# A change to a kernel

A Trainium2 kernel in raw Bass. Each change is traced through the code before it is run; then its result is given, and at the end why.

## The inputs

From the reference program:

~~~python
D_MODEL = 1024
BATCH = 1
SEQ = 512
DEPTH = 1
HEAD_DIM = 64
ROPE_DIM = HEAD_DIM // 4
ROPE_THETA = 500000.0
NORM_EPS = 1e-6
D_FF = 2816
NSA_HEADS = 8
NSA_KV_GROUPS = 2
NSA_HPG = NSA_HEADS // NSA_KV_GROUPS
CMP_BLOCK = 32
CMP_STRIDE = 16
CMP_HIDDEN = 2 * HEAD_DIM
SLC_BLOCK = 64
SLC_TOPN = 16
WIN = 512
Q_BLOCK = 128
FORCE = 1e9
DIL_PAIRS = ((128, 1), (512, 4), (2048, 16))
DIL_GROUPS = len(DIL_PAIRS)
DIL_HEADS = 4
DIL_BLOCK = 128
NSA_Q = NSA_HEADS * HEAD_DIM
NSA_KV = NSA_KV_GROUPS * HEAD_DIM
DIL_W = DIL_HEADS * HEAD_DIM
IN_SIZES = (NSA_Q, 6 * NSA_KV, 3 * NSA_HEADS, 3 * DIL_GROUPS * DIL_W, 2 * D_MODEL)
N_IN = sum(IN_SIZES)
NEG = -1e30
kernel_name = "hybrid_nsa_dilated_macaron_block"
_drawn_inputs = setup_inputs
def setup_inputs(seed: int = 0) -> dict:
    key = jax.random.key(seed)
    ks = jax.random.split(key, 20)
    f32 = jnp.float32
    def w(k, shape, fan_in):
        return jax.random.normal(k, shape, f32) * fan_in ** -0.5
    def gain(k, shape):
        return 1.0 + 0.02 * jax.random.normal(k, shape, f32)
    x = jax.random.normal(ks[0], (BATCH, SEQ, D_MODEL), f32)
    offset = jax.random.randint(ks[1], (BATCH, 1), 0, 4096, dtype=jnp.int32)
    positions = (offset + jnp.arange(SEQ, dtype=jnp.int32)[None, :]).astype(jnp.int32)
    return {
        "x": x,
        "positions": positions,
        "norm_ffn1": gain(ks[2], (DEPTH, D_MODEL)),
        "ffn1_w_in": w(ks[3], (DEPTH, D_MODEL, 2 * D_FF), D_MODEL),
        "ffn1_w_out": w(ks[4], (DEPTH, D_FF, D_MODEL), D_FF),
        "norm_mix": gain(ks[5], (DEPTH, D_MODEL)),
        "w_in": w(ks[6], (DEPTH, D_MODEL, N_IN), D_MODEL),
        "cmp_pos": 0.02 * jax.random.normal(ks[7], (DEPTH, 2, CMP_BLOCK, HEAD_DIM), f32),
        "cmp_w1": w(ks[8], (DEPTH, 2, CMP_BLOCK * HEAD_DIM, CMP_HIDDEN), CMP_BLOCK * HEAD_DIM),
        "cmp_w2": w(ks[9], (DEPTH, 2, CMP_HIDDEN, HEAD_DIM), CMP_HIDDEN),
        "w_branch_nsa": w(ks[10], (DEPTH, NSA_Q, D_MODEL), NSA_Q),
        "w_branch_dil": w(ks[11], (DEPTH, DIL_W, D_MODEL), DIL_W),
        "w_out": w(ks[12], (DEPTH, D_MODEL, D_MODEL), D_MODEL),
        "norm_ffn2": gain(ks[13], (DEPTH, D_MODEL)),
        "ffn2_w_in": w(ks[14], (DEPTH, D_MODEL, 2 * D_FF), D_MODEL),
        "ffn2_w_out": w(ks[15], (DEPTH, D_FF, D_MODEL), D_FF),
        "norm_final": gain(ks[16], (D_MODEL,)),
    }
def setup_inputs(seed=0):
    import zlib
    import numpy as np
    out = dict(_drawn_inputs(seed))
    spreads = {}
    factors = {'norm_ffn1': 6.455,
     'norm_mix': 8.0,
     'cmp_pos': 37.616,
     'norm_ffn2': 18.692,
     'norm_final': 8.163}
    for name, (base, spread) in spreads.items():
        noise = np.random.default_rng([zlib.crc32(name.encode()), seed]).standard_normal(out[name].shape)
        drawn = base * np.exp(spread * noise) if base else spread * noise
        out[name] = __import__('jax').numpy.asarray(drawn.astype(out[name].dtype))
    for name, factor in factors.items():
        out[name] = (out[name] * factor).astype(out[name].dtype)
    return out
~~~

## The kernel

This version passes the check below. Parts that the changes do not touch are left out, as marked.

~~~python
from contextlib import ExitStack
import numpy as np
import concourse.bass as bass
from concourse import mybir
ALU = mybir.AluOpType
ACT = mybir.ActivationFunctionType
AX = mybir.AxisListType
F32 = mybir.dt.float32
F32R = mybir.dt.float32r
BF16 = mybir.dt.bfloat16
I32 = mybir.dt.int32
P = 128
T = 512
D = 1024
FF = 2816
TT = T // P
KD = D // P
# ... lines 18 to 65 left out
def build(nc, x, positions, norm_ffn1, ffn1_w_in, ffn1_w_out, norm_mix, w_in, cmp_pos, cmp_w1, cmp_w2,
# ... lines 67 to 69 left out
    with outer:
        def sem(name):
            return outer.enter_context(nc.semaphore(name))
        def sb(name, shape, dt=F32, scope=outer):
            return scope.enter_context(nc.sbuf_tensor(name, shape, dt))
# ... lines 75 to 101 left out
        with ExitStack() as scope:
            x_nat = sb("x_nat", [P, TT, D], F32, scope)
# ... lines 104 to 125 left out
        y_parts = [(slots[10 + c], slots[i]) for c, i in enumerate((3, 7, 8, 9, 16, 17))]
        merged = [(slots[18 + m], slots[i]) for m, i in enumerate((0, 1, 2, 4, 5, 6, 26, 27))]
# ... lines 128 to 134 left out
        ps = outer.enter_context(nc.psum_tensor("ps", [P, 8, T], F32))
# ... lines 136 to 139 left out
        def columns(cols, c):
            MU.append((c * len(cols) * KD, [((i * KD * c, KD, c), win[:, :, at:at + c])
                                            for i, at in enumerate(cols)], True))
            return len(MU) - 1
        U_CTOK = columns([KCOL, KCOL + P], P)
        U_K = columns([KCOL + 2 * P, KCOL + 4 * P], P)
        MU.append((KD * VCOL, [((0, KD, VCOL), win[:, :, at:at + c], 0, to)
# ... lines 147 to 150 left out
        for u in range(2):
            MU.append((SLOT, [((i * KD * P, KD, P), wq[:, :, g, (2 * u + i) * DH:(2 * u + i + 1) * DH], 0, g * DH)
                              for i in range(2) for g in range(2)], True))
            U_Q.append(len(MU) - 1)
        U_VD = [columns([DCOL + 2 * DW + g * 256, DCOL + 2 * DW + g * 256 + P], P) for g in range(3)]
        def heads_swapped(cols):
            MU.append((SLOT, [((i * KD * P, KD, P), win[:, :, at + (DH - to):at + (DH - to) + DH], 0, to)
                              for i, at in enumerate(cols) for to in (0, DH)], True))
            return len(MU) - 1
        U_QK = [[(heads_swapped if g else lambda cols: columns(cols, P))(
# ... lines 161 to 164 left out
        def gate_unit(m):
            if m < KD:
                U_GM[m] = columns([MCOL + m * P, MCOL + D + m * P], P)
        gate_unit(0)
        gate_unit(1)
        for mm in range(KD // 2):
            gate_unit(2 * mm + 2)
            cs = slice(mm * 256, mm * 256 + 256)
            MU.append((6 * 256, [((0, 4, 256), nsa_w[0][:, :, cs], 0), ((0, 4, 256), nsa_w[1][:, :, cs], DH),
# ... lines 174 to 178 left out
        for mm in range(KD // 2):
            cs = slice(mm * 256, mm * 256 + 256)
            MU.append((SLOT, [((h * 1024, 4, 256), wo[:, 4 * h:4 * h + 4, cs]) for h in range(2)], True))
            U_WO.append(len(MU) - 1)
        FU = FT + 2 * KD
        MIX0 = FU
        FFN2 = MIX0 + len(MU)
# ... lines 186 to 188 left out
        for j in range(N_UNITS):
            n = len(MU[j - MIX0][1]) if MIX0 <= j < FFN2 else 2
            total[j % 2] += 16 * n
            landed_at.append(total[j % 2])
        landed = [sem("weights_landed_0"), sem("weights_landed_1")]
        hi_ready = sem("weight_hi_ready")
        lo_ready = sem("weight_lo_ready")
        part_landed = [sem(f"first_unit_part_landed_{h}") for h in range(3)]
        part_hi = sem("first_unit_part_hi_ready")
        part_lo = sem("first_unit_part_lo_ready")
        gate_hi = sem("second_unit_gate_hi_ready")
        gate_lo = sem("second_unit_gate_lo_ready")
        gain_landed = sem("first_gain_landed")
        more_gains = sem("other_gains_in_psum")
        cleared = sem("warm_up_operands_cleared")
        w1_landed = sem("cmp_w1_landed")
# ... lines 205 to 211 stand in the diff
        small_landed = sem("mixer_constants_landed")
        tokens_landed = sem("shifted_tokens_landed")
        out_landed = sem("out_landed")
        xt_psum = sem("x_transposed_in_psum")
        x_new = sem("residual_ready")
        g_hi = sem("xg_hi_ready")
        g_lo = sem("xg_lo_ready")
        sq_ready = sem("square_ready")
        acc_done = sem("squares_added")
        col_psum = sem("mean_square_in_psum")
        var_ready = sem("variance_ready")
# ... lines 223 to 229 left out
        ffn_sems = [{n: sem(f"ffn{i}_{n}") for n in
# ... lines 231 to 245 left out
        cmp_ready = sem("cmp_kv_ready")
# ... lines 247 to 271 left out
        ITEMS = []
        for hh in range(HPG):
            ITEMS.append(("cmp", hh))
            ITEMS += [("nsa", hh, i, qts) for qts in ((0, 1), (2,), (3,)) for i in range(2)]
        N_NSA = len(ITEMS)
        PER_HH = N_NSA // HPG
        for hp in range(2):
            for r in range(CLS):
                ITEMS += [("dil", hp, hl, r) for hl in range(2)]
        def spans(qts):
            ends = [0]
            for qt in qts:
                ends.append(ends[-1] + (qt + 1) * P)
            return [(qt, ends[j], (qt + 1) * P) for j, qt in enumerate(qts)]
        def width_of_item(it):
            return sum(w for _, _, w in spans(it[3]))
# ... lines 288 to 294 left out
        CH = [("t", U_CTOK, 0, "tok0"), ("t", U_CTOK, 1, "tok1"), ("t", U_K, 0, "ks"), ("t", U_K, 1, "kw")]
        CH += [("n", U_V, tt, "v") for tt in range(TT)]
        CH += [("t", U_Q[u], i, f"q{2 * u + i}") for u in range(2) for i in range(2)]
        N_CH1 = len(CH)
        CH += [("n", U_VD[g], tt, f"vd{g}") for g in range(3) for tt in range(TT)]
        CH += [("t", U_QK[0][g], i, f"{'qk'[i]}d0{g}") for g in range(3) for i in range(2)]
        N_CH2 = len(CH)
        CH += [("t", U_QK[1][g], i, f"{'qk'[i]}d1{g}") for g in range(3) for i in range(2)]
        N_CH3 = len(CH)
        CH += [("t", U_GM[m], i, f"gm{2 * m + i}") for m in range(2) for i in range(2)]
# ... lines 305 to 309 left out
        ROPED = [c for c, ch in enumerate(CH) if ch[3] in roped_slot]
        last_chunk = {}
        for c, ch in enumerate(CH):
            last_chunk[ch[1]] = c
        def final_view(tt):
            return w_raw[:, tt // 2, (tt % 2) * D:(tt % 2) * D + D]
# ... lines 316 to 319 left out
        def release(j):
            if j < MIX0:
# ... lines 322 to 324 left out
            u = j - MIX0
            if u in last_chunk:
                return proj_psum, last_chunk[u] + 1
            for m, unit in U_GM.items():
                if u == unit:
                    return gm_psum, m - 1
            for m2, unit in U_BR.items():
                if u == unit:
                    return br_psum, 2 * m2 + 2
            return wo_psum, 2 * U_WO.index(u) + 2
        def width_of(j):
            if MIX0 <= j < FFN2:
                return MU[j - MIX0][0]
            return SLOT if j - (FFN2 if j >= FFN2 else 0) < FT else HALF * P
        def ends_unit(c):
            return last_chunk[CH[c][1]] == c
        def chunks(a, b):
            return [("chunk", c) for c in range(a, b)]
        N_PRE = N_CH1 + 1
        C_V, C_Q = 4, 8
        STEPS = [("first_chunks",), ("chunk", 2, (0, KD // 2)), ("rstd",), ("chunk", 2, (KD // 2, KD)),
                 ("chunk", 3, (0, KD // 2)), ("row",), ("chunk", 3, (KD // 2, KD))]
        STEPS += chunks(C_V, C_Q + 1) + [("gates",), ("chunk", C_Q + 1), ("chunk", C_Q + 2), ("hidden",), ("chunk", C_Q + 3),
                                         ("hidden_t",), ("chunk", N_CH1, (0, KD // 2)), ("cmp_kv",),
                                         ("chunk", N_CH1, (KD // 2, KD)), ("read_rest",), ("attend", 0, len(ITEMS))]
        def pieces_of(c):
            k = KD // 2 if CH[c][0] == "n" else KD // 4
            return [(c, at, at + k) for at in range(0, KD, k)]
        PIECES = [piece for c in range(N_PRE, len(CH)) for piece in pieces_of(c)]
        N_QKV = sum(c < N_CH3 for c, _, _ in PIECES)
        QKV_STEPS, LAST_STEP = N_NSA + 2, len(ITEMS) - 2
        FILL, done = {}, 0
        for n in range(-1, len(ITEMS)):
            if done == len(PIECES):
                break
            goal = (N_QKV * (n + 1) / QKV_STEPS if n < QKV_STEPS else
                    N_QKV + (len(PIECES) - N_QKV) * (n + 1 - QKV_STEPS) / (LAST_STEP - QKV_STEPS))
            count = 2 if n == -1 else min(4, max(1, round(goal - done)))
            took = [piece for piece in PIECES[done:done + count] if piece[0] == PIECES[done][0]]
            FILL[n] = (took[0][0], (took[0][1], took[-1][2]))
            done += len(took)
        def filled(n):
            c, part = FILL.get(n, (0, (0, 0)))
            return c if part[1] == KD else None
        def fill_of(c):
            return [n for n, (cc, _) in FILL.items() if cc == c]
# ... lines 371 to 376 stand in the diff
            return name[1] == "d" and (name[0] == "q" or name[3] != "0")
        def bank_of(c):
            return 7 if c >= N_PRE else 5 if c == N_CH1 else c % 4
        def wo_bank(m):
            return m % 2 + (4 if m >= 4 else 0)
        def probs_t_of(n):
            if n < N_NSA:
                return probs_t[:, n % 2, :]
            return (probs_t[:, 0, :], probs_t[:, 1, :],
                    v_stage[:, :, :].rearrange("p t c -> p (t c)"))[(n - N_NSA) % 3]
        def wait_probs_t_free(eng, n):
            if n - N_NSA == 2:
                for tt in range(TT):
                    eng.wait_ge(class_landed[tt], 16 * CLS * 2)
            elif n - N_NSA > 2:
                eng.wait_ge(pv_psum, n - 2)
            elif n >= 2:
                eng.wait_ge(pv_psum, n - 1)
# ... lines 395 to 401 left out
        def load(sp, j, s, pieces):
            for piece in pieces:
# ... lines 404 to 409 left out
                sp.dma_start(dst, src).then_inc(landed[s], 16)
        def sync_ffn(sp, base, wi, wd, before=None):
            wi, wd = ktiles(wi[0]), ktiles(wd[0])
            k0 = base
            def up(i, s, wait):
                f = 2 * i + s
                if wait:
                    sp.wait_ge(lo_ready, k0 + f - 1)
                load(sp, None, (base + s) % 2,
                     [((0, KD, P), wi[:, :, bass.ds(f * P, P)]), ((KD * P, KD, P), wi[:, :, bass.ds(f * P + FF, P)])])
            if before:
                before()
            for s in range(1 if before else 0, 2):
                up(0, s, base > 0)
            with sp.Fori(1, FT // 2) as i:
                for s in range(2):
                    up(i, s, True)
            with sp.Fori(0, KD) as m:
                for s in range(2):
                    sp.wait_ge(lo_ready, k0 + FT + 2 * m + s - 1)
# ... lines 430 to 438 stand in the diff
            wi = ktiles(ffn1_w_in[0])
            for i in range(2):
                eng.dma_start(first_part(w_raw, h)[:, i],
                              wi[:, 2 * h:2 * h + 2, i * FF:i * FF + P]).then_inc(part_landed[h] if h < 3 else landed[0], 16)
        def second_gate(t):
            return t[:, 1, 0:KD * P]
        def x_bank(m):
# ... lines 446 to 457 stand in the diff
                sp.wait_ge(lo_ready, j - 1)
                load(sp, j, j % 2, pieces)
                if u == U_Q[0]:
                    sp.wait_ge(proj_read, 2)
                    for kv in range(2):
                        for par in range(2):
                            for g in range(2):
                                sp.dma_start(pool[par * DH:par * DH + DH, 12 + 2 * kv + g, 0:T - par],
                                             pool[g * DH:g * DH + DH, 10 + kv, par:T]).then_inc(tokens_landed, 16)
            sync_ffn(sp, FFN2, ffn2_w_in, ffn2_w_out)
            ov = out[0].rearrange("(t p) d -> p t d", p=P)
            for tt in range(TT):
                sp.wait_ge(fin_act, tt + 1)
                sp.wait_ge(fin_dve, tt + 1)
                sp.dma_start(ov[:, tt, :], final_view(tt)).then_inc(out_landed, 16)
            sp.wait_ge(out_landed, 16 * TT)
# ... lines 474 to 484 left out
        def pool_rope(pl, c):
            r = ROPED.index(c)
            x = pool[:, slot_of[CH[c][3]], :]
            pl.wait_ge(proj_read, c + 1)
            if r:
                pl.wait_ge(rope_done, r)
            for at in (0, DH):
                for i, j in ((0, 8), (8, 0)):
                    pl.dma_start(tmp_a[at + i:at + i + 8, :], x[at + j:at + j + 8, :]).then_inc(swap_landed, 16)
            nc.gpsimd.tensor_tensor(tmp_b[:, :], x, cos_t[:, :], ALU.mult).then_inc(cos_ready, 1)
            pl.wait_ge(swap_landed, 64 * (r + 1))
            nc.gpsimd.tensor_tensor(tmp_a[:, :], tmp_a[:, :], sin_t[:, :], ALU.mult).then_inc(sin_ready, 1)
            pl.wait_ge(cos_ready, r + 1)
            pl.wait_ge(sin_ready, r + 1)
            out_, a, b = pool[:, roped_slot[CH[c][3]], :], tmp_a[:, :], tmp_b[:, :]
            if roped_by_class(CH[c][3]):
                out_ = out_.rearrange("p (r i) -> p i r", r=CLS)
                a, b = (t.rearrange("p (i r) -> p i r", r=CLS) for t in (a, b))
            nc.gpsimd.tensor_tensor(out_, a, b, ALU.add).then_inc(rope_done, 1)
        def pool_values_by_class(pl, c):
            _, _, tt, name = CH[c]
            pl.wait_ge(proj_read, c + 1)
            n = P // CLS
            for r in range(CLS):
                pl.dma_start(v_dil[tt * n:tt * n + n, r, int(name[2]), :],
                             v_stage[r:P:CLS, tt, :]).then_inc(class_landed[tt], 16)
        @block.gpsimd
        def _(pl):
# ... lines 513 to 519 stand in the diff
            pl.dma_start(mask[:, :], masks).then_inc(small_landed, 16)
            for kv, dst in enumerate(cmp_w1_tiles):
                pl.dma_start(dst, cmp_w1[0, kv].rearrange("(j q) h -> q j h", q=P)).then_inc(w1_landed, 16)
            pl.dma_start(w2[:, :, :], cmp_w2[0].rearrange("v h d -> h v d")).then_inc(small_landed, 16)
            nc.gpsimd.memset(k_cmp[:, :], 0.0)
            nc.gpsimd.memset(probs_t[:, :, :], 0.0).then_inc(padded, 1)
            for c in range(len(CH)):
                if c in ROPED:
                    pool_rope(pl, c)
                elif by_class(CH[c][3]):
                    pool_values_by_class(pl, c)
            pool_squares(pl, 2)
            pool_squares(pl, 3)
# ... lines 533 to 553 left out
        def act_token_squares(act, tt):
            if tt:
                act.wait_ge(acc_done, 2 * tt)
            nc.scalar.activation(square[:, :, :].rearrange("p a c -> p (a c)"), x_nat[:, tt, :], ACT.Square,
                                 accum_out=x_sums[:, tt:tt + 1]).then_inc(acc_done, 2)
# ... lines 559 to 573 left out
        def act_ffn(act, i, base, norm):
# ... lines 575 to 580 left out
            act_std(act, norm)
# ... lines 582 to 596 left out
            with act.Fori(0, KD // 2 - 1) as it:
                for ml in range(2):
                    act_split(act, base + FT + 2 * ml + 2, 2 * it)
                    act_split(act, base + FT + 2 * ml + 3, 2 * it)
                    act_gain(act, norm + 1, ml, 2 * it)
            for ml in range(2):
                for h in range(2):
                    act_split(act, base + FU - 2 + 2 * ml + h)
                act_gain(act, norm + 1, KD - 2 + ml)
                if ml == 0:
                    nc.scalar.activation(warm[:, :], ones[:, 0:1], ACT.Sqrt)
        def act_exp(act, n):
            it, e, b = ITEMS[n], n % 2, 2 * (n % 2)
# ... lines 610 to 612 left out
            if it[0] == "cmp":
                nc.scalar.activation(probs[:, e, 0:2 * P], probs[:, e, 0:2 * P], ACT.Exp, scale=SCALE).then_inc(exp_ready, 1)
                return
            if it[0] == "nsa":
                parts = [(g, at, w, g * len(it[3]) + j, g * len(it[3]) + j)
                         for g in range(2) for j, (_, at, w) in enumerate(spans(it[3]))]
# ... lines 619 to 625 left out
        def act_copy_probs(act, n):
            it, pt = ITEMS[n], probs_t_of(n)
# ... lines 628 to 630 left out
            if it[0] == "cmp":
                nc.scalar.activation(both[0:NC], ps[0:NC, 4:6, :], ACT.Copy).then_inc(pt_act, 1)
            elif it[0] == "nsa":
# ... lines 634 to 654 left out
        def act_attend(act, a, b):
            act_exp(act, a)
            act_exp(act, a + 1)
            for n in range(a, b):
                act_copy_probs(act, n)
                if n + 2 < b:
                    act_exp(act, n + 2)
                if n > a and ends_pair(n - 1) is not None:
                    act_y(act, n - 1)
                c = filled(n - 1)
                if c is not None and ends_unit(c):
                    act_split(act, MIX0 + CH[c][1] + 2)
                if splits_y(n) is not None:
                    act_split_y(act, splits_y(n))
            act_y(act, b - 1)
            act_split_y(act, 5)
        @block.scalar
# ... lines 672 to 693 stand in the diff
            act_ffn(act, 0, 0, 0)
            for step in STEPS:
                if step[0] == "first_chunks":
                    act_split(act, MIX0 + 2)
                elif step[0] == "chunk":
                    if step[-1] != (0, KD // 2) and ends_unit(step[1]):
                        act_split(act, MIX0 + CH[step[1]][1] + 2)
                elif step[0] == "rstd":
                    act_std(act, 1)
                elif step[0] == "gates":
                    act.wait_ge(proj_read, C_Q)
                    g = gates[:, :, :].rearrange("p t c -> p (t c)")
                    nc.scalar.activation(g, g, ACT.Sigmoid).then_inc(gate_ready, 1)
                elif step[0] == "hidden":
# ... lines 708 to 711 left out
                elif step[0] == "attend":
                    act_attend(act, step[1], step[2])
            act.wait_ge(proj_read, len(CH))
            act_sigmoid(act, 0)
            act_sigmoid(act, 1)
            for m in range(KD):
                if m % 2 == 0 and m + 2 < KD:
                    act_split(act, MIX0 + U_GM[m + 2] + 2)
                act.wait_ge(merged_ready, m + 1)
                nc.scalar.activation(merged[m][0][:, :], gate_args(m)[0], ACT.Copy).then_inc(m_hi, 1)
                if m % 2:
                    act_split(act, MIX0 + U_BR[m // 2] + 2)
                if m + 2 < KD:
                    act_sigmoid(act, m + 2)
                    if m % 2:
                        act_split(act, MIX0 + U_GM[m + 2] + 2)
            for m in range(KD):
                act_gain(act, 2, m)
                if m % 2:
                    act_split(act, MIX0 + U_WO[m // 2] + 2)
# ... lines 732 to 745 left out
        def dve_split(dve, j, it=0, half=None):
            s, k = j % 2, j
            if j >= N_UNITS:
                return
            w = width_of(j)
            c = slice(0, w) if half is None else slice(half * w // 2, (half + 1) * w // 2)
            dve.wait_ge(hi_ready, k + 1 + 2 * it)
            lo = V.tensor_tensor(w_lo[:, s, c], w_raw[:, s, c], w_hi[:, s, c].bitcast(F32), ALU.subtract)
            if half != 0:
                lo.then_inc(lo_ready, 1)
# ... lines 756 to 769 left out
        def dve_first_copy(dve, m):
            V.tensor_copy(xT[:, m, :], x_bank(m)).then_inc(x_new, 1)
# ... lines 772 to 778 left out
        def dve_rstd(dve, n):
# ... lines 780 to 784 left out
            V.tensor_scalar(var, ps[:, 7, 0:2 * TT].rearrange("p (t two) -> p t two", two=2)[:, :, 0] if n else x_sums[:, :],
                            1.0 / D, EPS, ALU.mult, ALU.add).then_inc(var_ready, 1)
# ... lines 787 to 805 left out
        def dve_ffn(dve, i, base, norm):
# ... lines 807 to 819 left out
            def residual(m0, it=0):
                v = KD * (norm + 1) + m0 + it
# ... lines 822 to 824 left out
                dve_gain(dve, norm + 1, m0, it)
            dve_rstd(dve, norm)
            dve_split(dve, base + 2)
            dve_row(dve, norm)
            evac(0, 0)
            dve_split(dve, base + 3)
# ... lines 831 to 833 left out
            with dve.Fori(1, FT // 2 - 1) as it:
                for s in range(2):
                    dve_split(dve, base + s + 2, it)
                    evac(2 * it + s, s)
            for s in range(2):
                dve_split(dve, base + FT + s)
# ... lines 840 to 842 left out
            with dve.Fori(0, KD // 2 - 1) as it:
                for ml in range(2):
                    dve_split(dve, base + FT + 2 * ml + 2, 2 * it)
                    dve_split(dve, base + FT + 2 * ml + 3, 2 * it)
                    residual(ml, 2 * it)
            for ml in range(2):
                for h in range(2):
                    dve_split(dve, base + FU - 2 + 2 * ml + h)
                residual(KD - 2 + ml)
        def dve_rope_tables(dve, part):
            angle = sin_t[:, :]
            if part == 0:
# ... lines 855 to 857 left out
            elif part == 1:
# ... lines 859 to 875 left out
        def dve_chunk(dve, c):
            kind, _, i, name = CH[c]
            dve.wait_ge(proj_psum, c + 1)
            b = bank_of(c)
# ... lines 880 to 888 left out
            elif name in ("gm0", "gm1", "gm2", "gm3"):
# ... lines 890 to 910 left out
        def dve_prepare(dve, n):
            it, e, b = ITEMS[n], n % 2, 2 * (n % 2)
            dve.wait_ge(scores_psum, n + 1)
            if it[0] == "cmp":
# ... lines 915 to 923 left out
            if it[0] == "nsa":
                for g in range(2):
                    for j, (_, at, w) in enumerate(spans(it[3])):
# ... lines 927 to 935 left out
        def dve_factor(dve, n):
            it, e = ITEMS[n], n % 2
            dve.wait_ge(exp_ready, n + 1)
            if it[0] == "cmp":
# ... lines 940 to 948 left out
            elif it[0] == "nsa":
                _, hh, i, qts = it
# ... lines 951 to 956 left out
                for g in range(2):
                    for j, (_, at, w) in enumerate(spans(qts)):
# ... lines 959 to 970 left out
                            ALU.subtract).then_inc(y_lo_ready, 1)
        def dve_attend(dve, a, b):
            dve_prepare(dve, a)
            dve_prepare(dve, a + 1)
            dve.wait_ge(gate_ready, 1)
            dve_factor(dve, a)
            for n in range(a, b):
                c = filled(n - 1)
                if c is not None:
                    dve_chunk(dve, c)
                if n + 1 < b:
# ... lines 982 to 996 stand in the diff
            V.memset(tmp_b[:, :], 0.0).then_inc(cleared, 1)
            dve.wait_ge(const_landed, 16)
            dve.wait_ge(gains_psum, 1)
            V.tensor_copy(vec_cols[:, 0:KD], ps[:, 7, 0:KD]).then_inc(gains_ready, 1)
            dve.wait_ge(gains_ready, 1)
            dve_split_first(dve, 0)
            for m in range(KD):
# ... lines 1004 to 1014 stand in the diff
            for m in range(2, 6):
                dve_first_copy(dve, m)
            dve_ffn(dve, 0, 0, 0)
            for step in STEPS:
                if step[0] == "rstd":
                    dve_rstd(dve, 1)
                    dve_split(dve, MIX0 + 2)
                elif step[0] == "row":
                    dve_row(dve, 1)
                    dve_chunk(dve, 0)
                    dve_chunk(dve, 1)
                    dve_chunk(dve, 2)
                elif step[0] == "chunk":
                    c = step[1]
                    if c > 2 and step[-1] != (0, KD // 2):
                        dve_chunk(dve, c)
                        if ends_unit(c) and c != C_Q + 3:
                            dve_split(dve, MIX0 + CH[c][1] + 2)
                    if c == C_Q:
                        dve_tokens(dve)
                elif step[0] == "hidden_t":
                    dve.wait_ge(hidt_psum, 1)
                    V.tensor_copy(hid_t[:, :, :].rearrange("p a c -> p (a c)"), ps[:, 7, 256:384]).then_inc(hidt_ready, 1)
                elif step[0] == "cmp_kv":
# ... lines 1039 to 1045 stand in the diff
            for m in range(KD):
                if m % 2 == 0 and m + 2 < KD:
                    dve_split(dve, MIX0 + U_GM[m + 2] + 2)
                b0 = merge_banks(m)[1]
                ga, gb = gate_args(m)
                dve.wait_ge(sig_ready, m + 1)
                dve.wait_ge(br_psum, m + 1)
                V.tensor_tensor(ga, ps[:, b0, :], ga, ALU.mult)
                V.tensor_tensor(gb, ps[:, b0 + 1, :], gb, ALU.mult).then_inc(merge_read, 1)
                dve.wait_ge(merge_read, m + 1)
                V.tensor_tensor(ga, ga, gb, ALU.add).then_inc(merged_ready, 1)
                dve.wait_ge(m_hi, m + 1)
                V.tensor_tensor(merged[m][1][:, :], ga, merged[m][0][:, :].bitcast(F32),
                                ALU.subtract).then_inc(m_lo, 1)
                if m % 2:
                    dve_split(dve, MIX0 + U_BR[m // 2] + 2)
                if m + 2 < KD:
# ... lines 1063 to 1067 left out
                    if m % 2:
                        dve_split(dve, MIX0 + U_GM[m + 2] + 2)
            for m in range(KD):
# ... lines 1071 to 1073 left out
                if m % 2:
                    dve_split(dve, MIX0 + U_WO[m // 2] + 2)
# ... lines 1076 to 1078 left out
            for tt in range(TT):
                dve.wait_ge(fin_psum, tt + 1)
                V.tensor_scalar(final_view(tt)[:, T:D], ps[:, 2 * tt + 1, :], rstd_col[:, tt:tt + 1], None,
                                ALU.mult).then_inc(fin_dve, 1)
        mm = nc.tensor.matmul
        def three_pass(out, pairs, before=None, first=True, final=True):
            for i, ((ah, al), (bh, bl)) in enumerate(pairs):
# ... lines 1086 to 1089 left out
                last = mm(out, al, bh, start=False, stop=(final and i == len(pairs) - 1))
# ... lines 1091 to 1108 left out
        def pe_final_early(pe):
            pe.wait_ge(z_ready, KD - 1)
            for tt in range(TT):
                for m in range(KD - 1):
                    if m < 4 or tt < 2:
                        pe_final(tt, m)
        def moving(k):
            return xg_hi[:, k, :], xg_lo[:, k, :]
        def two_products(out, sl, before):
            for k in range(KD):
                before(k)
                for i in range(2):
# ... lines 1121 to 1129 stand in the diff
                    pe.wait_ge(x_new, m - 5)
                for tt in range(TT):
                    last = nc.tensor.transpose(x_bank(m)[:, tt * P:tt * P + P], x_nat[:, tt, m * P:m * P + P], ident)
                last.then_inc(xt_psum, 1)
        def pe_other_gains(pe):
            pe.wait_ge(x_new, KD)
            pe.wait_ge(vec_landed, 16 * 4)
            nc.tensor.transpose(ps[:, 7, 0:64], vec_rows[:, :], ident[0:64, 0:64]).then_inc(more_gains, 1)
        def pe_ffn(pe, i, base, norm):
            S = ffn_sems[i]
            k0 = base
            def up(f, s, steps=()):
                sl = (base + s) % 2
                first = norm == 0 and isinstance(f, int) and f < 2
                if not first:
                    pe.wait_ge(lo_ready, k0 + f + 1)
                elif f == 1:
                    pe.wait_ge(x_new, 4)
# ... lines 1148 to 1155 stand in the diff
                            else:
                                pe.wait_ge(lo_ready, 1)
                        pe.wait_ge(g_lo, KD * norm + k + 1)
                    last = list(two_products((ps[:, 0, :], ps[:, 1, :]), sl, operands))[1]
                    last.then_inc(S["unit_done"], 1)
                    return
                if not (isinstance(f, int) and f < 2):
                    pe.wait_ge(S["gate_scaled"], f - 1)
                u, v = ([(wtile(sl, (i * KD + k) * P), moving(k)) for k in range(KD)] for i in range(2))
                three_pass(ps[:, 2 * s, :], u)
                if steps:
                    steps[0]()
                    if norm == 0:
# ... lines 1169 to 1176 left out
            def down(m0, it=0, first=False, between=None):
                bank = ps[:, 4 + m0 % 2, :]
                v = KD * (norm + 1) + m0 + it
# ... lines 1180 to 1195 left out
            up(1, 1, (lambda: pe_col(pe, norm) if norm else pe_other_gains(pe), lambda: pe_row(pe, norm)))
            with pe.Fori(1, FT // 2) as it:
                for s in range(2):
                    up(2 * it + s, s)
            down(0, 0, True)
            down(1, 0, True)
            with pe.Fori(1, KD // 2 - 1) as it:
                for ml in range(2):
                    down(ml, 2 * it)
            down(KD - 2)
            down(KD - 1, between=(lambda: pe_final_early(pe)) if i else None)
        def pe_chunk(pe, c, part=(0, KD)):
# ... lines 1208 to 1214 stand in the diff
            if kind == "t":
                pairs = [(wtile(sl, (i * KD + k) * P), moving(k)) for k in range(*part)]
                last = three_pass(bank, pairs, first=part[0] == 0, final=part[1] == KD)
            else:
                def wm(t, k):
                    if name == "v":
                        return t[:, sl, k * VCOL:(k + 1) * VCOL]
                    return t[:, sl, 0:SLOT].rearrange("p (i k r) -> p i k r", i=2, k=KD)[:, :, k, :]
                def tokens(t, k):
                    return t[:, k, i * P:i * P + P]
                out_ = bank[:, 0:VCOL] if name == "v" else bank[:, 0:256].rearrange("p (i r) -> p i r", i=2)
                last = three_pass(out_, [((tokens(xg_hi, k), tokens(xg_lo, k)), (wm(w_hi, k), wm(w_lo, k)))
                                         for k in range(*part)], first=part[0] == 0, final=part[1] == KD)
            if part[1] == KD:
                last.then_inc(proj_psum, 1)
        def pe_scores(pe, n):
            it, b = ITEMS[n], 2 * (n % 2)
            if n >= 2:
                pe.wait_ge(exp_ready, n - 1)
            if it[0] == "cmp":
# ... lines 1235 to 1238 left out
                for qt in range(TT):
                    for g in range(2):
                        rows = slice(g * DH, g * DH + DH)
# ... lines 1242 to 1245 left out
            if it[0] == "nsa":
                _, hh, i, qts = it
# ... lines 1248 to 1250 left out
                for qt, at, w in spans(qts):
                    for g in range(2):
                        rows = slice(g * DH, g * DH + DH)
# ... lines 1254 to 1257 left out
            _, hp, hl, c = it
# ... lines 1259 to 1262 left out
            cols = slice(c * P, c * P + P)
            for g, out_, keys in ((1, ps[:, b + 1, 0:P], cols), (0, ps[:, b, :], slice(0, T)), (2, ps[:, b + 1, P:2 * P], cols)):
                half = 1 - hl if g else hl
                rows = slice(half * DH, half * DH + DH)
                last = mm(out_, pool[rows, QD[hp] + g, cols], pool[rows, KDS[hp] + g, keys], start=(g != 2), stop=(g != 1))
            last.then_inc(scores_psum, 1)
        def pe_transpose_probs(pe, n):
            it, e = ITEMS[n], n % 2
# ... lines 1271 to 1273 left out
            else:
                pe.wait_ge(proj_read, N_PRE)
            if it[0] == "cmp":
# ... lines 1277 to 1287 left out
        def pe_values(pe, n):
            it, e = ITEMS[n], n % 2
            if it[0] == "dil" and it[2] == 0:
                return
            pe.wait_ge(pt_act, n + 1)
            pair = n // PER_HH if n < N_NSA else 4 + (n - N_NSA) // 8
            if pair:
                pe.wait_ge(y_read, pair)
            if it[0] == "cmp":
                for g in range(2):
                    last = mm(ps[g * DH:g * DH + DH, 6, :], v_cmp[:, g, :], probs_t[0:NC, e, g * T:g * T + T],
                              start=True, stop=False)
                last.then_inc(pv_psum, 1)
                return
            if it[0] == "nsa":
                _, hh, i, qts = it
                for qt, at, w in spans(qts):
                    for kt in range(qt + 1):
                        for g in range(2):
                            last = mm(ps[g * DH:g * DH + DH, 6, qt * P:qt * P + P], v_nsa[:, kt, i, g * DH:g * DH + DH],
                                      probs_t[:, e, g * T + at + kt * P:g * T + at + kt * P + P],
                                      start=False, stop=(i == 1 and kt == qt and qt == TT - 1))
                last.then_inc(pv_psum, 1)
                return
            _, hp, hl, c = it
            if n == N_NSA + 1:
                for tt in range(TT):
                    pe.wait_ge(class_landed[tt], 16 * CLS * 2)
            terms = [(0, kt, kt * P) for kt in range(TT)] + [(1, c, T), (2, c, T + P)]
            for j, (g, kt, at) in enumerate(terms):
                for h in range(2):
                    last = mm(ps[h * DH:h * DH + DH, 6, c * P:c * P + P],
                              v_dil[:, kt, g, hp * P + h * DH:hp * P + h * DH + DH],
                              probs_t_of(n - 1 + h)[:, at:at + P], start=(j == 0), stop=(j == len(terms) - 1))
            last.then_inc(pv_psum, 2)
        def pe_fill(pe, n):
            c, part = FILL[n]
            pe.wait_ge(lo_ready, MIX0 + CH[c][1] + 1)
            pe_chunk(pe, c, part)
        def pe_attend(pe, a, b):
            pe_scores(pe, a)
            pe_scores(pe, a + 1)
            pe_fill(pe, -1)
            for n in range(a, b):
# ... lines 1332 to 1341 stand in the diff
            pe_values(pe, b - 1)
            pe_merge_gate(pe, 2, 1)
        def pe_merge_gate(pe, m, i):
            sl = (MIX0 + U_GM[m]) % 2
            last = three_pass(ps[:, merge_banks(m)[0][i], :], [(wtile(sl, (i * KD + k) * P), moving(k)) for k in range(KD)])
            if i:
                last.then_inc(gm_psum, 1)
# ... lines 1349 to 1355 stand in the diff
            nc.tensor.transpose(ps[:, 7, 0:KD], vec_rows[0:KD, :], ident[0:KD, 0:KD]).then_inc(gains_psum, 1)
            pe_first_transposes(pe, 0)
            pe_first_transposes(pe, 1)
            pe_ffn(pe, 0, 0, 0)
            for step in STEPS:
                if step[0] == "first_chunks":
                    pe.wait_ge(lo_ready, MIX0 + 1)
                    for last in two_products((ps[:, 0, :], ps[:, 1, :]), MIX0 % 2,
                                             lambda k: pe.wait_ge(g_lo, KD + k + 1)):
                        last.then_inc(proj_psum, 1)
                elif step[0] == "chunk":
                    c = step[1]
                    pe.wait_ge(lo_ready, MIX0 + CH[c][1] + 1)
                    pe_chunk(pe, c, *step[2:])
                elif step[0] == "rstd":
                    pe_col(pe, 1)
                elif step[0] == "row":
                    pe_row(pe, 1)
                elif step[0] == "hidden":
# ... lines 1375 to 1382 left out
                elif step[0] == "hidden_t":
# ... lines 1384 to 1388 left out
                elif step[0] == "cmp_kv":
# ... lines 1390 to 1398 left out
                elif step[0] == "read_rest":
                    pe.wait_ge(proj_read, N_CH1)
                    pe.wait_ge(cmp_ready, 1)
                elif step[0] == "attend":
# ... lines 1403 to 1405 left out
            pe.wait_ge(exp_ready, len(ITEMS))
            pe.wait_ge(pt_act, len(ITEMS))
            pe.wait_ge(y_read, 6)
            for p in range(KD // 2):
                for m in (2 * p + 2, None, 2 * p + 3):
                    if m is None:
                        j = MIX0 + U_BR[p]
# ... lines 1413 to 1423 left out
                    elif 2 < m < KD:
                        pe.wait_ge(lo_ready, MIX0 + U_GM[m] + 1)
# ... lines 1426 to 1429 left out
            pe.wait_ge(lo_ready, MIX0 + U_WO[0] + 1)
            pe.wait_ge(merge_read, KD - 1)
            sl = (MIX0 + U_WO[0]) % 2
# ... lines 1433 to 1439 left out
            for m in range(2, KD):
                sl = (MIX0 + U_WO[m // 2]) % 2
                pe.wait_ge(lo_ready, MIX0 + U_WO[m // 2] + 1)
# ... lines 1443 to 1467 left out
def kernel(**inputs):
# ... lines 1469 to 1472 left out
    def give(name, a):
        arrays[name] = a
        args.append(nc.dram_tensor(name, a.shape, mybir.dt.from_np(a.dtype), kind="ExternalInput").ap())
# ... lines 1476 to 1480 left out
    args.append(nc.dram_tensor("out_0", (1, T, D), F32, kind="ExternalOutput").ap())
# ... lines 1482 to 1484 left out
~~~

## The check

Each version is built for the chip and then run in the instruction-level simulator with its race detector on. The run must end, and the outputs must be finite and agree with the reference within bounds. A version can fail by a data race, a semaphore race, a deadlock, NaN or inf, wrong values, a read of memory that it has not written, or a refusal by the build. The simulator fills memory that was never written with NaN and refuses most reads of bytes that still belong to an earlier tile.

## Change 1, to the kernel above

~~~diff
--- before.py
+++ after.py
@@ -205,7 +205,7 @@
         hidden_psum = sem("cmp_hidden_in_psum")
         const_landed = sem("const_landed")
         vec_landed = sem("gains_and_cmp_pos_landed")
-        x_landed = [sem(f"x_features_landed_{h}") for h in range(4)]
+        x_landed = [sem(f"x_features_landed_{h}") for h in range(2)]
         gains_psum = sem("gains_in_psum")
         gains_ready = sem("gains_ready")
         pos_landed = sem("positions_landed")
@@ -371,6 +371,13 @@
         assert done == len(PIECES) and max(fill_of(N_CH2 - 1)) < N_NSA - 2 and max(fill_of(N_CH3 - 1)) < N_NSA + 5 \
             and max(FILL) < len(ITEMS) - 1
         assert all(max(fill_of(N_CH2 + 2 * hh)) >= PER_HH * (hh + 1) - 3 for hh in range(3))
+        SPLITS = {0: [(CH[C_Q + 3][1] + 2, 0)], 1: [(CH[C_Q + 3][1] + 2, 1)]}
+        for n in FILL:
+            if filled(n) is not None and ends_unit(filled(n)):
+                unit = CH[filled(n)][1] + 2
+                wanted = min([m for m in FILL if CH[FILL[m][0]][1] == unit], default=n + 3)
+                for half in range(2):
+                    SPLITS.setdefault(n + 1 + half + (wanted > n + 3), []).append((unit, half))
         def by_class(name):
             return name in ("vd1", "vd2")
         def roped_by_class(name):
@@ -430,9 +437,6 @@
                     load(sp, None, (base + s) % 2,
                          [((0, 6, P), wd[:, s * HALF:s * HALF + 6, bass.ds(m * P, P)]),
                           ((6 * P, 5, P), wd[:, s * HALF + 6:(s + 1) * HALF, bass.ds(m * P, P)])])
-        def load_x(eng, q, pair):
-            cols, tts = slice(q * D // 4, (q + 1) * D // 4), slice(2 * pair, 2 * pair + 2)
-            eng.dma_start(x_nat[:, tts, cols], x[0].rearrange("(t p) d -> p t d", p=P)[:, tts, cols]).then_inc(x_landed[q], 16)
         def first_part(t, h):
             return t[:, 0, 0:SLOT].rearrange("p (i k c) -> p i k c", i=2, k=KD)[:, :, 2 * h:2 * h + 2, :]
         def load_first(eng, h):
@@ -446,12 +450,12 @@
             return ps[:, 2 + m if m < 6 else m - 4, :]
         @block.sync
         def _(sp):
+            xv = x[0].rearrange("(t p) d -> p t d", p=P)
             def first_loads():
-                for q, pairs in enumerate(((0, 1), (0,), (0, 1), (0,))):
-                    for pair in pairs:
-                        load_x(sp, q, pair)
-                for h in range(2, 4):
-                    load_first(sp, h)
+                for h in range(2):
+                    cols = slice(h * D // 2, (h + 1) * D // 2)
+                    for tt in range(TT):
+                        sp.dma_start(x_nat[:, tt, cols], xv[:, tt, cols]).then_inc(x_landed[h], 16)
             sync_ffn(sp, 0, ffn1_w_in, ffn1_w_out, first_loads)
             for u, (_, pieces, _) in enumerate(MU):
                 j = MIX0 + u
@@ -513,7 +517,7 @@
             for i, g in ((1, norm_mix[0]), (2, norm_ffn2[0]), (3, norm_final)):
                 pl.dma_start(vec_rows[i * KD:i * KD + KD, :], g.rearrange("(m p) -> m p", p=P)).then_inc(vec_landed, 16)
             pl.dma_start(vec_rows[32:64, :], cmp_pos[0].rearrange("v (j r) d -> (v j) (r d)", r=2)).then_inc(vec_landed, 16)
-            pl.wait_ge(x_landed[3], 32)
+            pl.wait_ge(x_landed[1], 16 * TT)
             pl.dma_start(cos_t[:, :].bitcast(I32), positions.broadcast_to([P, T])).then_inc(pos_landed, 16)
             pool_squares(pl, 1)
             pl.wait_ge(ffn_sems[0]["unit_done"], FU)
@@ -672,22 +676,20 @@
         def _(act):
             act.dma_start(vec_rows[0:KD, :], norm_ffn1[0].rearrange("(m p) -> m p", p=P)).then_inc(gain_landed, 16)
             act.dma_start(const[:, :], consts).then_inc(const_landed, 16)
-            load_first(act, 0)
-            load_x(act, 1, 1)
-            load_first(act, 1)
-            load_x(act, 3, 1)
+            for h in range(4):
+                load_first(act, h)
             act.wait_ge(cleared, 1)
             nc.scalar.activation(warm[:, :], warm[:, :], ACT.Copy)
             act_split_first(act, 0)
             act.wait_ge(gains_ready, 1)
             for m in range(KD):
                 act_first_hi(act, m)
+                if m == 3:
+                    for h in range(2):
+                        act.wait_ge(x_landed[h], 16 * TT)
+                    act_token_squares(act, 0)
                 if m % 2 and m < KD - 1:
                     act_split_first(act, m // 2 + 1)
-                if m == 5:
-                    for q in range(4):
-                        act.wait_ge(x_landed[q], 32)
-                    act_token_squares(act, 0)
             act_split_second(act)
             for tt in range(1, TT):
                 act_token_squares(act, tt)
@@ -982,15 +984,12 @@
                     dve_factor(dve, n + 1)
                 if n + 2 < b:
                     dve_prepare(dve, n + 2)
-                if c is not None and ends_unit(c):
-                    dve_split(dve, MIX0 + CH[c][1] + 2, half=0)
-                c = filled(n - 2)
-                if c is not None and ends_unit(c):
-                    dve_split(dve, MIX0 + CH[c][1] + 2, half=1)
+                for unit, half in SPLITS.get(n, ()):
+                    dve_split(dve, MIX0 + unit, half=half)
                 if splits_y(n - 1) is not None:
                     dve_split_y(dve, splits_y(n - 1))
-            if filled(b - 2) is not None:
-                dve_split(dve, MIX0 + CH[filled(b - 2)][1] + 2, half=1)
+            for unit, half in SPLITS.get(b, ()):
+                dve_split(dve, MIX0 + unit, half=half)
         @block.vector
         def _(dve):
             V.memset(warm[:, :], 0.0)
@@ -1004,11 +1003,11 @@
                 dve.wait_ge(g_hi, m + 1)
                 V.scalar_tensor_tensor(out=xg_lo[:, m, :], in0=x_bank(m), scalar=gains[:, 0, m:m + 1],
                                        in1=xg_hi[:, m, :].bitcast(F32), op0=ALU.mult, op1=ALU.subtract).then_inc(g_lo, 1)
+                if m == 1:
+                    dve_first_copy(dve, 0)
+                    dve_first_copy(dve, 1)
                 if m % 2 and m < KD - 1:
                     dve_split_first(dve, m // 2 + 1)
-                if m == 3:
-                    dve_first_copy(dve, 0)
-                    dve_first_copy(dve, 1)
             dve_first_copy(dve, 6)
             dve_first_copy(dve, 7)
             dve_split_second(dve)
@@ -1039,7 +1038,6 @@
                     dve.wait_ge(cmp_psum, 1)
                     V.tensor_copy(k_cmp[:, 0:NC], ps[:, 7, 384:384 + NC])
                     V.tensor_copy(v_cmp[:, :, :].rearrange("p a c -> p (a c)"), ps[0:NC, 7, 0:P]).then_inc(cmp_ready, 1)
-                    dve_split(dve, MIX0 + CH[C_Q + 3][1] + 2)
                 elif step[0] == "attend":
                     dve_attend(dve, step[1], step[2])
             dve_split_y(dve, 5)
@@ -1121,9 +1119,9 @@
                     last = three_pass(out[i], [(wtile(sl, (i * KD + k) * P), moving(k))], first=k == 0, final=k == KD - 1)
                     if k == KD - 1:
                         yield last
-        def pe_first_transposes(pe, q):
-            pe.wait_ge(x_landed[q], 32)
-            for m in range(2 * q, 2 * q + 2):
+        def pe_first_transposes(pe, h):
+            pe.wait_ge(x_landed[h], 16 * TT)
+            for m in range(h * KD // 2, (h + 1) * KD // 2):
                 if m == 5:
                     pe.wait_ge(gains_ready, 1)
                 if m > 5:
@@ -1148,8 +1146,8 @@
                     pe.wait_ge(gate_lo, 1)
                 if isinstance(f, int) and f == 0:
                     def operands(k):
-                        if norm == 0 and k in (2, 4):
-                            pe_first_transposes(pe, k // 2 + 1)
+                        if norm == 0 and k == 2:
+                            pe_first_transposes(pe, 1)
                         if norm == 0 and k % 2 == 0:
                             if k < KD - 2:
                                 pe.wait_ge(part_lo, k // 2 + 1)
@@ -1208,7 +1206,9 @@
             kind, u, i, name = CH[c]
             sl = (MIX0 + u) % 2
             bank = ps[:, bank_of(c), :]
-            if part[0] == 0 and bank_of(c) == 7:
+            if part[0] == 0 and c == N_PRE:
+                pe.wait_ge(cmp_ready, 1)
+            elif part[0] == 0 and bank_of(c) == 7:
                 pe.wait_ge(proj_read, c)
             elif part[0] == 0 and c >= 4:
                 pe.wait_ge(proj_read, c - 3)
@@ -1332,10 +1332,13 @@
                 pe_transpose_probs(pe, n)
                 if n + 2 < b:
                     pe_scores(pe, n + 2)
-                if n > a:
+                late = n > a + 1 and ITEMS[n - 1][0] == "cmp"
+                if n > a and not late:
                     pe_values(pe, n - 1)
                 if n in FILL:
                     pe_fill(pe, n)
+                if late:
+                    pe_values(pe, n - 1)
             pe.wait_ge(lo_ready, MIX0 + U_GM[2] + 1)
             pe.wait_ge(proj_read, len(CH))
             pe_merge_gate(pe, 2, 0)
@@ -1349,7 +1352,7 @@
         @block.tensor
         def _(pe):
             pe.wait_ge(cleared, 1)
-            for _ in range(3):
+            for _ in range(5):
                 mm(ps[:, 6, :], tmp_b[:, 0:P], tmp_b[:, :], start=True, stop=True)
             pe.wait_ge(const_landed, 16)
             pe.wait_ge(gain_landed, 16)
~~~

### Trace

1. Hunks in order.
- `x_landed`: four semaphores become two.
- `SPLITS`: new build-time table of DVE weight-split halves, keyed by item.
- `load_x` is removed. SP now issues eight x DMAs (two column halves by four row tiles).
- Pool waits `x_landed[1]` at 64.
- ACT issues all four `load_first` parts, and the tile-0 squares move to after m == 3.
- `dve_attend` takes its splits from `SPLITS`.
- The copies of x_bank 0 and 1 move to after m == 1.
- The split after `cmp_kv` is removed.
- `pe_first_transposes` takes a half h and covers four m.
- `operands` calls it at k == 2 only, with 1.
- `pe_chunk` waits `cmp_ready` for c == N_PRE.
- `pe_attend` delays the values of a cmp item behind the fill.
- Warm-up matmuls into bank 6 go from three to five.

2. Are the x counts right? Each half h gets four `dma_start` calls, each with `then_inc(x_landed[h], 16)`, so the final count is 64. Every wait is `16 * TT` = 64, the full total. The Trainium skill's DMA page says only the full count means that all data has landed, and this is the full count. Columns are 0:512 for h = 0 and 512:1024 for h = 1. `pe_first_transposes(pe, h)` reads m = 4h to 4h+3, columns 512h to 512h+511. The shapes match.

3. Does moving the first-unit parts from SP to ACT mix increments of `landed[0]`? Part 3 sends two DMAs, 32 in all, which equals `landed_at[0]` (`16 * n`, n = 2). SP's next load on that parity is f = 2, behind `sp.wait_ge(lo_ready, k0 + f - 1)`, that is `lo_ready` >= 1. PE awaits that same count for the last parts of unit 0, so it stands for the end of unit 0's split. The split bodies are left out, but the order they imply is the one the SP wait expresses.

4. ACT's squares of tile 0: `act.wait_ge(x_landed[h], 16 * TT)` for both h comes before the read of `x_nat[:, 0, :]`. The x DMAs depend on no compute, so nothing there can block.

5. PE start, after the change. The unchanged lines after the warm-up are:
`pe_first_transposes(pe, 0)`
`pe_first_transposes(pe, 1)`
`pe_ffn(pe, 0, 0, 0)`
The last hunk covers old lines 1349 to 1355 and ends at `pe.wait_ge(gain_landed, 16)`, and no hunk follows it. Both calls therefore remain. Formerly the arguments meant quarters 0 and 1 (m = 0 to 3). Now they mean halves, so m = 0 to 7 are all transposed here.

6. Does the first full pass deadlock? m = 0 to 4 go to banks 2 to 6. m = 5 goes to bank 7 after `gains_ready` >= 1. m = 6 goes to bank 2 after `x_new` >= 1, and m = 7 to bank 3 after `x_new` >= 2. DVE makes copies 0 and 1 inside its loop after m == 1, which needs `g_hi` 2. ACT gives that from m = 0 and 1, with `act_split_first(act, 0)` and `(act, 1)` on landed weights. No wait there needs PE's FFN, so the pass completes and `xt_psum` reaches 8.

7. The unit-0 loop comes next. `operands(k)` contains `if norm == 0 and k == 2: pe_first_transposes(pe, 1)`. This runs m = 4 to 7 a second time, writing banks 6, 7, 2 and 3 again and taking `xt_psum` to 12. Its waits are `x_landed[1]` >= 64, `gains_ready` >= 1 and `x_new` >= 1 and 2. All of them were already met by the first pass, so they order nothing new.

8. Who reads those banks at that time? DVE's loop has `V.scalar_tensor_tensor(out=xg_lo[:, m, :], in0=x_bank(m), ...)`, so at m = 4 it reads bank 6 and at m = 5 bank 7. At m = 6 and 7 it reads banks 2 and 3. After the loop, `dve_first_copy(dve, 6)` and `(dve, 7)` read banks 2 and 3. Then `for m in range(2, 6)` reads banks 6 and 7 for m = 4 and 5.

9. Is PE's second write ordered after these reads? By k == 2 the last data wait PE has passed is `pe.wait_ge(g_lo, KD * norm + k + 1)` with k = 1, so `g_lo` >= 2. That covers DVE's m = 0 and 1 only. The `x_new` >= 2 wait covers copies 0 and 1 only. The reads for m = 4 to 7 lie later in DVE's program, so nothing makes PE wait for them.

10. Is it ordered before them instead? DVE's m = 4 read needs `g_hi` >= 5, from ACT. The body of `act_first_hi` is left out. If it awaits `xt_psum` as m + 1, the first pass already supplies 5 to 8 and the reads are free to start before or during the second write. An absolute threshold that passed when `xt_psum` ended at 8 cannot exceed 8, and the first pass alone reaches 8. So no wait on that semaphore can hold out for the second pass, and the suspicion stands.

11. Would equal data excuse it? `x_nat` still holds the same values, so the rewrite yields the same numbers. The Trainium skill's PSUM page states that a TensorE write and another engine's read of one bank and quadrant at once raise `PSUM_COLLISION`, so the race holds whatever the values. A detector that works from ordering sees PE writing bank 6 and DVE reading bank 6 with no edge between them.

12. Remaining places.
- Five warm-up matmuls into bank 6 precede m = 4 on the same engine.
- For c == N_PRE, `cmp_ready` comes from the DVE copy that reads bank 7 last in `cmp_kv`. Later fills keep `proj_read` >= c.
- `SPLITS[0]` and `[1]` place the removed split in items 0 and 1. The later entries depend on the FILL schedule, and the asserts do not show a cycle.
- The late cmp values stay ahead of the next item's values in PE's order, since `pe_values(n - 1)` still runs within trip n.

13. Weighing. The duplicated half-1 transposes are certain at the start of the run, before any attention code. They block nothing and keep the values equal, so neither a hang nor wrong numbers comes first. The forecast is a reported race on PSUM banks 6, 7, 2 or 3 between PE's second transposes and the ACT or DVE reads.

Verdict before the run: it fails with a data race (chance of passing: 5 in 100).

### Result

The version failed with a data race.

~~~text
PsumBankConflict: PSUM bank conflict (core 0): PE WRITE(ps) and the earlier Activation READ(ps) both use PSUM bank 6, partitions 0-31, and nothing orders them: the earlier instruction is Activation instruction #20 and engine PE is only synchronized with Activation instructions through #14.
Prior Instruction I-710 : ACT Activation wait:S[x_transposed_in_psum]>=5 out=[dt.float32r@xg_hi_set+2048:[[4096, 128], [1, 512]]] in=[dt.float32@ps_set+3072:[[4096, 128], [1, 512]], 0, dt.float32@vec_cols_set+4:[[64, 128], [1, 1]], 0] func=ActivationFunctionType.Copy  update:S[xg_hi_ready]++1
Current Instruction I-3016 :  PE Matmult wait:S[x_features_landed_1]>=64 out=[dt.float32@ps_set+3072:[[4096, 128], [1, 128]]] in=[dt.float32@const_set:[[260, 128], [1, 128]], dt.float32@x_nat_set+512:[[4096, 128], [1, 128]]] start_tensor_calc=True stop_tensor_calc=True is_transpose=True tile_size=(128, 128) tile_position=(0, 0) 
~~~

## Trying a fix

Step 7 found it: the matmult behind `x_features_landed_1` >= 64 is the second m = 4 transpose, offset 3072 being bank 6 (3072/512). Activation #20, released at `x_transposed_in_psum` >= 5, reads it; PE knows Activation through #14. Half 1 needs one call, at k == 2.

~~~diff
--- before.py
+++ after.py
@@ -1359,5 +1359,4 @@
             nc.tensor.transpose(ps[:, 7, 0:KD], vec_rows[0:KD, :], ident[0:KD, 0:KD]).then_inc(gains_psum, 1)
             pe_first_transposes(pe, 0)
-            pe_first_transposes(pe, 1)
             pe_ffn(pe, 0, 0, 0)
             for step in STEPS:
~~~

Only m = 0 to 3 now precede the FFN; m = 4 to 7 run once at k == 2, so `xt_psum` ends at 8 and `act_first_hi` for m = 4 likely waits for the only write. Before k == 2 PE needs `g_lo` >= 2, and DVE makes copies 0 and 1 right after that, so `x_new` >= 2 cannot block. The remaining risk lies in the first run of the `SPLITS` order and the late cmp values. Chance of passing: 88 in 100.

The patched version passed the check.

The run confirms that one call for half 1 suffices, and that the `SPLITS` order and the late cmp values end with accepted outputs in the simulator; the patched version was not run on a chip. It proves none of those hunks alone. The patch cures the fault: banks 6, 7, 2 and 3 get half 1 once, at k == 2. It gives up no part of the change; no other place to mend shows in the printed code.

## Why change 1 failed

The Trainium skill's PSUM page gives the rule: guard PSUM by bank and quadrant, not by address. Before the change the four calls, two before `pe_ffn` and two in `operands`, each covered a different quarter, so every m was transposed once and its readers waited for that only write.

The rewrite holds equal values, but the same page says that a TensorE write and a ScalarE read of one bank and quadrant at once raise `PSUM_COLLISION`, with colliding reads mostly wrong. A run on the chip could thus end in that error with wrong values if they overlap (not run).

The trace in hindsight. Step 5 decided it, by noting that both calls remain, and steps 7 to 9 showed the rewrite unordered. Step 6 names `act_split_first(act, 1)` beside what gives `g_hi` 2, but ACT runs it only after `act_first_hi` for m = 1, so that count does not depend on it; the step's conclusion is unaffected.

Step 10 rested on the left-out body of `act_first_hi`; the message bears out its reading, since the ACT read waits for m + 1 with m = 4. Steps 8 and 9 followed DVE's reads, while the pair reported is PE against ACT, which step 13 allowed for. The pass of the patched version closes the doubts of step 12 for the simulator.

To carry over. When a helper's argument changes its unit, as here from quarter to half, recount the coverage of every call, those outside the diff included, and check that no write to a PSUM bank and quadrant can overlap another engine's access to it, even if the write repeats the values already there.
